# A change to a kernel

A Trainium2 kernel in Tile. Each change is traced through the code before it is run; then its result is given, and at the end why.

## The inputs

From the reference program:

~~~python
D_MODEL = 1024
BATCH = 1
SEQ = 512
DEPTH = 2
GLA_HEADS = 4
GLA_DK = D_MODEL // (4 * GLA_HEADS)
GLA_DV = D_MODEL // (2 * GLA_HEADS)
GLA_GATE_RANK = 16
GLA_GATE_TEMP = 16.0
GLA_CHUNK = 64
MOBA_HEADS = 8
MOBA_DH = D_MODEL // (2 * MOBA_HEADS)
MOBA_BLOCK = 256
MOBA_TOPK = 3
MOBA_QCHUNK = 32
CONV_CH = D_MODEL // 2
CONV_K = 3
POOL_CH = D_MODEL // 2
POOL_WINDOWS = (2, 4, 8, 16)
POOL_GROUP = POOL_CH // len(POOL_WINDOWS)
D_FF = 4 * D_MODEL
EPS = 1e-6
GLA_QK = GLA_HEADS * GLA_DK
GLA_V = GLA_HEADS * GLA_DV
MOBA_W = MOBA_HEADS * MOBA_DH
EVEN_SPLITS = (GLA_QK, GLA_QK, GLA_V, GLA_V, GLA_GATE_RANK, MOBA_W, MOBA_W, MOBA_W)
EVEN_IN = sum(EVEN_SPLITS)
ODD_SPLITS = (CONV_CH, CONV_CH, CONV_CH, POOL_CH)
ODD_IN = sum(ODD_SPLITS)
N_EVEN = (DEPTH + 1) // 2
N_ODD = DEPTH // 2
kernel_name = "hybrid_gla_moba_conv_pool_trunk"
_drawn_inputs = setup_inputs
def setup_inputs(seed: int = 0) -> dict:
    key = jax.random.key(seed)
    ks = jax.random.split(key, 16)
    f32 = jnp.float32
    def nrm(k, shape, fan_in):
        return jax.random.normal(k, shape, f32) * (fan_in ** -0.5)
    def gain(k, shape):
        return 1.0 + 0.02 * jax.random.normal(k, shape, f32)
    return {
        "x": jax.random.normal(ks[0], (BATCH, SEQ, D_MODEL), f32),
        "norm_mix": gain(ks[1], (DEPTH, D_MODEL)),
        "norm_mlp": gain(ks[2], (DEPTH, D_MODEL)),
        "w_o": nrm(ks[3], (DEPTH, D_MODEL, D_MODEL), D_MODEL),
        "w1": nrm(ks[4], (DEPTH, D_MODEL, D_FF), D_MODEL),
        "w2": nrm(ks[5], (DEPTH, D_FF, D_MODEL), D_FF),
        "even_w_in": nrm(ks[6], (N_EVEN, D_MODEL, EVEN_IN), D_MODEL),
        "gla_w_gate2": nrm(ks[7], (N_EVEN, GLA_GATE_RANK, GLA_QK), GLA_GATE_RANK),
        "gla_b_gate": 0.1 * jax.random.normal(ks[8], (N_EVEN, GLA_QK), f32),
        "gla_out_norm": gain(ks[9], (N_EVEN, GLA_DV)),
        "moba_q_norm": gain(ks[10], (N_EVEN, MOBA_DH)),
        "moba_k_norm": gain(ks[11], (N_EVEN, MOBA_DH)),
        "odd_w_in": nrm(ks[12], (N_ODD, D_MODEL, ODD_IN), D_MODEL),
        "conv_w": nrm(ks[13], (N_ODD, CONV_K, CONV_CH), CONV_K),
        "pool_w": nrm(ks[14], (N_ODD, len(POOL_WINDOWS), POOL_GROUP, POOL_GROUP), POOL_GROUP),
        "pool_scale": gain(ks[15], (N_ODD, POOL_CH)),
    }
def setup_inputs(seed=0):
    import zlib
    import numpy as np
    out = dict(_drawn_inputs(seed))
    spreads = {}
    factors = {'gla_b_gate': 2.681,
     'gla_out_norm': 13.836,
     'moba_q_norm': 8.0,
     'moba_k_norm': 8.0,
     'pool_scale': 26.186,
     'norm_mlp': 4.692}
    for name, (base, spread) in spreads.items():
        noise = np.random.default_rng([zlib.crc32(name.encode()), seed]).standard_normal(out[name].shape)
        drawn = base * np.exp(spread * noise) if base else spread * noise
        out[name] = jnp.asarray(drawn.astype(out[name].dtype))
    for name, factor in factors.items():
        out[name] = (out[name] * factor).astype(out[name].dtype)
    return out
~~~

## The kernel

This version passes the check below.

~~~python
from contextlib import ExitStack
import concourse.bass as bass
import concourse.tile as tile
from concourse import mybir
from concourse._compat import with_exitstack
F32 = mybir.dt.float32
F32R = mybir.dt.float32r
U32 = mybir.dt.uint32
AF = mybir.ActivationFunctionType
ALU = mybir.AluOpType
AX = mybir.AxisListType
P = 128
S = 512
KT = 8
EPS = 1e-6
BIG = 1e30
WARM = 17
LAT = (5.5, 2.4, 3.2, 2.9, 2.2)
GLAT = (1.15, 1.0, 1.75, 1.4, 2.1)
V_MIX = 0
V_MLP = 16
V_GLAN = 32
V_PSC = 33
V_CONV = 37
V_QN = 49
V_KN = 50
V_CQ = 51
V_CK = 55
V_N = 59
C_ID = 0
C_ONE = 128
C_DIST = 256
C_RST = 768
C_ICNT = 1280
C_MASK = 1344
C_N = 1472
@with_exitstack
def kernel_body(
    ctx: ExitStack,
    tc: tile.TileContext,
    xT: bass.AP,
    w: bass.AP,
    vec: bass.AP,
    con: bass.AP,
    wglr: bass.AP,
    wg2: bass.AP,
    poolw: bass.AP,
    out: bass.AP,
):
    nc = tc.nc
    act, dve, pool, pe = nc.scalar, nc.vector, nc.gpsimd, nc.tensor
    cp = ctx.enter_context(tc.tile_pool(name="cp", bufs=1))
    wp = ctx.enter_context(tc.tile_pool(name="wp", bufs=4))
    np_ = ctx.enter_context(tc.tile_pool(name="np", bufs=2))
    ps = ctx.enter_context(
        tc.tile_pool(name="ps", bufs=2, space=bass.MemoryType.PSUM, reuse_waits="tile")
    )
    x = None
    kk = cp.tile([P, KT, S], F32R, tag="x", name="kk")
    A = cp.tile([P, 32, S], F32R, name="A")
    cn = cp.tile([P, C_N], F32, name="cn")
    vc = cp.tile([P, V_N], F32, name="vc")
    g2 = cp.tile([97, 256], F32, name="g2")
    eps_c = cp.tile([P, 1], F32, name="eps_c")
    one_c = cp.tile([P, 1], F32, name="one_c")
    act.preload_act_table_set("natural_log_exp_and_others")
    dve.memset(eps_c, EPS)
    dve.memset(one_c, 1.0)
    ones_r = cp.tile([P, P], F32R, name="ones_r")
    warm = cp.tile([P, 64], F32, name="warm")
    dve.memset(warm, 0.0)
    ident = cn[:, C_ID : C_ID + P]
    ones = cn[:, C_ONE : C_ONE + P]
    dist = cn[:, C_DIST : C_DIST + S]
    rst = cn[:, C_RST : C_RST + S]
    icnt = cn[:, C_ICNT : C_ICNT + 64].rearrange("p (g t) -> p g t", g=4)
    gmask = cn[:, C_MASK : C_MASK + P]
    def col(i, n=1):
        return vc[:, i : i + n]
    def mm_tile(name):
        return ps.tile([P, 2, S], F32, tag="mm", name=name, bufs=2)
    def m_tile(name, tag="tp"):
        return ps.tile([P, S], F32, tag=tag, name=name, bufs=2 if tag == "s" else 1)
    wcount = [0]
    ready = []
    AHEAD = 2
    def block_parts(n):
        i = wcount[0]
        wcount[0] += 1
        raw = wp.tile([P, 1024], F32, tag="raw", name=f"raw{i}", bufs=2)
        hi = wp.tile([P, 1024], F32R, tag="whi", name=f"whi{i}")
        lo = wp.tile([P, 1024], F32R, tag="wlo", name=f"wlo{i}")
        ready.append((hi, lo))
        for q in range(n):
            c = slice(q * 1024 // n, (q + 1) * 1024 // n)
            nc.sync.dma_start(raw[:, c], w[i, :, c])
            act.copy(hi[:, c], raw[:, c])
            dve.tensor_sub(lo[:, c], raw[:, c], hi[:, c].bitcast(F32))
            yield
    def emit_block():
        for _ in block_parts(1):
            pass
    def wblock():
        while len(ready) < AHEAD + 1 and wcount[0] < w.shape[0]:
            emit_block()
        return ready.pop(0)
    def mm3(o, w_hi, w_lo, a_hi, a_lo, start, stop, swap=False):
        if swap:
            w_hi, w_lo, a_hi, a_lo = a_hi, a_lo, w_hi, w_lo
        pe.matmul(o, w_hi, a_hi, start=start, stop=False)
        pe.matmul(o, w_hi, a_lo, start=False, stop=False)
        pe.matmul(o, w_lo, a_hi, start=False, stop=stop)
    def t_unit_g(name, acts):
        o = mm_tile(name)
        n = len(acts)
        for b in range(n // 4):
            hi, lo = wblock()
            hi = hi.rearrange("p (k n) -> p k n", k=4)
            lo = lo.rearrange("p (k n) -> p k n", k=4)
            for kk in range(4):
                k = b * 4 + kk
                for j in range(2):
                    c = slice(j * P, (j + 1) * P)
                    mm3(o[:, j, :], hi[:, kk, c], lo[:, kk, c], A[:, acts[k][0], :], A[:, acts[k][1], :],
                        k == 0, k == n - 1)
                if k < n - 1:
                    yield
        return o
    def drain(g):
        while True:
            try:
                next(g)
            except StopIteration as e:
                return e.value
    def t_unit(name, acts):
        return drain(t_unit_g(name, acts))
    def tok_g(name, evac):
        blocks = []
        for half in range(2):
            o = mm_tile(f"{name}{half}")
            for k in range(KT):
                if half == 0 and k % 2 == 0:
                    blocks.append(wblock())
                hi, lo = blocks[k // 2]
                c = slice((k % 2) * S, (k % 2 + 1) * S)
                for j in range(2):
                    t = slice((2 * half + j) * P, (2 * half + j + 1) * P)
                    mm3(o[:, j, :], hi[:, c], lo[:, c], A[:, k, t], A[:, 8 + k, t], k == 0, k == KT - 1, swap=True)
                if k == KT - 1:
                    evac(half, o)
                yield
    class Plan:
        def __init__(self, banks):
            self.free = {t: [0.0] * n for t, n in banks.items()}
            self.done = {}
            self.now = 0.0
        def due(self, st):
            name, cost, deps, bank, fn = st
            t = 0.0
            for d, lat in deps:
                if d not in self.done:
                    return None
                t = max(t, self.done[d] + lat)
            if bank is not None:
                tag, n, _ = bank
                if self.free[tag] is None:
                    return None
                t = max(t, sorted(self.free[tag])[n - 1])
            return t
        def take(self, st):
            name, cost, deps, bank, fn = st
            self.now += cost
            self.done[name] = self.now
            if bank is not None:
                tag, n, keep = bank
                fr = sorted(self.free[tag])
                self.free[tag] = fr[n:] + [self.now + keep] * n
            fn()
        def fill(self, gen):
            try:
                got = next(gen)
            except StopIteration:
                return False
            self.now += 1.3
            if got is not None:
                self.done[got] = self.now
            return True
        def run(self, steps, gen):
            steps = list(steps)
            more = True
            while steps:
                times = [self.due(st) for st in steps]
                pick = next((i for i, t in enumerate(times) if t is not None and t <= self.now), None)
                if pick is None:
                    if more:
                        more = self.fill(gen)
                        if more:
                            continue
                    pick = min((t, i) for i, t in enumerate(times) if t is not None)[1]
                    self.now = max(self.now, times[pick])
                self.take(steps.pop(pick))
    class Pump:
        def __init__(self, gen):
            self.gen, self.acc = gen, 0.0
        def __call__(self, n=1.0):
            self.acc += n
            while self.acc >= 1.0:
                self.acc -= 1.0
                next(self.gen, None)
        def rest(self):
            for _ in self.gen:
                pass
    def gain_rsqrt(out_, vp, n, y0, t):
        act.activation(y0, vp, AF.Ln, scale=1.0 / n, bias=eps_c)
        act.activation(y0, y0, AF.Exp, scale=-0.5)
        dve.scalar_tensor_tensor(t, y0, -0.5 / n, y0, op0=ALU.mult, op1=ALU.mult)
        dve.scalar_tensor_tensor(t, vp, n * EPS, t, op0=ALU.add, op1=ALU.mult)
        dve.scalar_tensor_tensor(out_, t, 1.5, y0, op0=ALU.add, op1=ALU.mult)
    H = [(k, 8 + k) for k in range(KT)]
    O = [(16 + k, 24 + k) for k in range(KT)]
    def split_h(k, gcol, src, c=slice(0, S)):
        act.activation(A[:, k, c], src[:, k, c], AF.Copy, scale=col(gcol + k))
        dve.scalar_tensor_tensor(
            A[:, 8 + k, c], src[:, k, c], col(gcol + k), A[:, k, c].bitcast(F32), op0=ALU.mult, op1=ALU.subtract
        )
    def sumsq(ss, k, name, src, first=False):
        sq = ss if k == 0 else np_.tile([P, S], F32, tag="nt", name=f"sq_{name}{k}")
        if first and k % 2 == 0:
            pool.tensor_mul(sq, src[:, k, :], src[:, k, :])
        else:
            act.activation(sq, src[:, k, :], AF.Square)
        if k > 0:
            (dve if first else pool).tensor_add(ss, ss, sq)
    def norm_rs(ss, name):
        o = m_tile(f"nps_{name}")
        hi, lo = (np_.tile([P, S], F32R, tag="nt", name=f"ss{i}_{name}") for i in range(2))
        act.copy(hi, ss)
        dve.tensor_sub(lo, ss, hi.bitcast(F32))
        pe.matmul(o, ones_r, hi, start=True, stop=False)
        pe.matmul(o, ones_r, lo, start=False, stop=True)
        y0 = np_.tile([P, S], F32, tag="nt", name=f"y0_{name}")
        t = np_.tile([P, S], F32, tag="nt", name=f"t_{name}")
        rs = np_.tile([P, S], F32, tag="rs", name=f"rs_{name}", bufs=1)
        gain_rsqrt(rs, o, 1024.0, y0, t)
        return rs
    def bc2(t):
        return t[:, None, :].to_broadcast([P, 2, S])
    def x_add(o, n):
        dve.tensor_add(x[:, 2 * n : 2 * n + 2, :], x[:, 2 * n : 2 * n + 2, :], o)
    class Norm:
        def __init__(self, name, gcol):
            self.name, self.gcol = name, gcol
            self.ss = np_.tile([P, S], F32, tag="ss", name=f"ss_{name}", bufs=1)
        def step(self, k):
            split_h(k, self.gcol, x)
            sumsq(self.ss, k, self.name, x)
        def rs(self):
            return norm_rs(self.ss, self.name)
    def mlp(l, nrm, nxt):
        with ExitStack() as c2:
            mp = c2.enter_context(tc.tile_pool(name=f"mp{l}", bufs=2, reuse_waits="tile"))
            E = mp.tile([P, 16, S], F32R, tag="E", name=f"E{l}", bufs=1)
            st = {}
            def aslot(f):
                i = f % 8
                if (f // 8) % 2 == 0:
                    return A[:, 16 + i, :], A[:, 24 + i, :]
                return E[:, i, :], E[:, 8 + i, :]
            def apair(f):
                i = f % 8
                if (f // 8) % 2 == 0:
                    return A[:, 16 + i : 18 + i, :], A[:, 24 + i : 26 + i, :]
                return E[:, i : i + 2, :], E[:, 8 + i : 10 + i, :]
            def m1(g):
                for q in range(4):
                    f = 8 * g + 2 * q
                    o = t_unit(f"m1_{l}_{f}", H)
                    if "rs" not in st:
                        st["rs"] = nrm.rs()
                    r = mp.tile([P, 2, S], F32, tag="r", name=f"r_{l}_{f}")
                    dve.scalar_tensor_tensor(r, o, 0.0, bc2(st["rs"]), op0=ALU.max, op1=ALU.mult)
                    act.activation(r, r, AF.Square)
                    hi, lo = apair(f)
                    act.copy(hi, r)
                    dve.tensor_sub(lo, r, hi.bitcast(F32))
            def last_unit(g, n):
                ws = [[t.rearrange("p (k n) -> p k n", k=4) for t in wblock()] for _ in range(2)]
                for j, c0, c1 in ((0, 0, S), (1, 0, S // 2), (1, S // 2, S)):
                    c = slice(j * P, (j + 1) * P)
                    row = 2 * n + j
                    o = m_tile(f"m2_{l}_{g}_{n}_{j}_{c0}", "tp" if c0 else "s")
                    for k in range(8):
                        hi, lo = ws[k // 4]
                        ah, al = aslot(8 * g + k)
                        mm3(o[:, c0:c1], hi[:, k % 4, c], lo[:, k % 4, c], ah[:, c0:c1], al[:, c0:c1], k == 0, k == 7)
                    dve.tensor_add(x[:, row, c0:c1], x[:, row, c0:c1], o[:, c0:c1])
                    nc.sync.dma_start(out[row * P : (row + 1) * P, c0:c1], x[:, row, c0:c1])
            def m2(g):
                for n in range(4):
                    if nxt is None and g == 3 and n == 3:
                        last_unit(g, n)
                        return
                    o = mm_tile(f"m2_{l}_{g}_{n}")
                    for b in range(2):
                        hi, lo = wblock()
                        hi = hi.rearrange("p (k n) -> p k n", k=4)
                        lo = lo.rearrange("p (k n) -> p k n", k=4)
                        for kk in range(4):
                            k = 4 * b + kk
                            ah, al = aslot(8 * g + k)
                            for j in range(2):
                                c = slice(j * P, (j + 1) * P)
                                mm3(o[:, j, :], hi[:, kk, c], lo[:, kk, c], ah, al, k == 0, k == 7)
                    x_add(o, n)
                    if g == 3:
                        for k in (2 * n, 2 * n + 1):
                            if nxt is not None:
                                nxt.step(k)
                            else:
                                nc.sync.dma_start(out[k * P : (k + 1) * P, :], x[:, k, :])
            m1(0)
            m1(1)
            m2(0)
            m1(2)
            m2(1)
            m1(3)
            m2(2)
            m2(3)
    def even_mixer(nrm, nxt):
        nonlocal x
        ops = ExitStack()
        kp = ops.enter_context(tc.tile_pool(name="kp", bufs=1, reuse_waits="tile"))
        gp = ops.enter_context(tc.tile_pool(name="gp", bufs=1, reuse_waits="tile"))
        ms = ExitStack()
        mp = ms.enter_context(tc.tile_pool(name="mb", bufs=2, reuse_waits="tile"))
        order = ExitStack()
        order.enter_context(tc.manual_schedule(engines={mybir.EngineType.PE}))
        wu = m_tile("warmup")
        for _ in range(WARM):
            pe.matmul(wu[0:64, 0:64], warm, warm, start=True, stop=True)
        xin = kp.tile([P, KT, S], F32, name="xin")
        h0, h1 = slice(0, S // 2), slice(S // 2, S)
        for k in range(KT):
            nc.sync.dma_start(xin[:, k, h0], xT[:, k, h0])
            if k == 0:
                nc.sync.dma_start(vc, vec)
            split_h(k, V_MIX, xin, h0)
            if k % 2 == 0:
                parts = block_parts(2)
            next(parts, None)
        next(parts, None)
        for k in range(KT):
            nc.sync.dma_start(xin[:, k, h1], xT[:, k, h1])
            split_h(k, V_MIX, xin, h1)
        nc.sync.dma_start(cn, con)
        pool.tensor_copy(ones_r, ones)
        nc.sync.dma_start(g2, wg2)
        wr = gp.tile([P, KT, 32], F32, name="wr")
        nc.sync.dma_start(wr, wglr)
        for k in range(KT):
            sumsq(nrm.ss, k, "n0", xin, True)
        tiny = kp.tile([P, 64], F32, name="tiny")
        rs_t = tiny[:, 0:4]
        rs2_t = tiny[:, 4:8]
        qg = tiny[:, 8:12]
        ksum = tiny[:, 12:16]
        pen = tiny[:, 16:32].rearrange("p (t h) -> p t h", t=2)
        for p in range(4):
            dve.tensor_mul(qg[:, p : p + 1], col(V_QN), col(V_CQ + p))
        va = xin[:, 0:4, :]
        q1 = xin[:, 4:6, :]
        kc = xin[:, 6, :].rearrange("p (a s t) -> p a s t", a=2, s=4)
        ra = xin[:, 7, :]
        halves = (slice(0, 64), slice(64, 128))
        kS = [(kk[:, 2 * p, :], kk[:, 2 * p + 1, :]) for p in range(4)]
        qS = [(A[:, 20 + p, :], A[:, 28 + p, :]) for p in range(4)]
        kL = [gp.tile([P, 2, S], F32R, tag=f"sl{r}", name=f"kl{r}") for r in range(2)]
        sls = {}
        vb = [A[:, i : i + 2, :].rearrange("p a (h d) -> p (a h) d", d=P) for i in (16, 18, 24, 26)]
        G = gp.tile([P, 2, S], F32, name="G")
        B = gp.tile([P, 2, S], F32, name="B")
        eb = gp.tile([P, 2, S], F32, name="eb")
        dec = gp.tile([P, 2, 4, 2], F32, name="dec")
        dec2 = gp.tile([P, 2, 4], F32, name="dec2")
        blast = gp.tile([P, 16], F32, name="blast")
        held = {}
        def hold(which):
            def f(half, o):
                held[which, half] = o
            return f
        def qk_norm(which, half):
            o = held[which, half]
            nm = f"{which}{half}"
            sm = kp.tile([P, 4, 16], F32, tag="sm", name=f"sm_{nm}", bufs=2)
            v, y0, tt, f = (sm[:, i, :].rearrange("p (t h) -> p t h", t=2) for i in range(4))
            for j in range(2):
                sq = mp.tile([P, S], F32, tag="pt", name=f"sq_{nm}{j}", bufs=6)
                act.activation(sq, o[:, j, :], AF.Square)
                dve.tensor_reduce(v[:, j, :], sq.rearrange("p (h d) -> p h d", d=64), axis=AX.X, op=ALU.add)
            hh = slice(2 * half, 2 * half + 2)
            dve.tensor_mul(v, v, rs2_t[:, hh, None].to_broadcast([P, 2, 8]))
            gain_rsqrt(f, v, 64.0, y0, tt)
            dve.tensor_mul(f, f, rs_t[:, hh, None].to_broadcast([P, 2, 8]))
            kns = []
            for j in range(2):
                kn = mp.tile([P, S], F32, tag="pt", name=f"kn_{nm}{j}", bufs=6)
                dve.tensor_mul(
                    kn.rearrange("p (h d) -> p h d", d=64),
                    o[:, j, :].rearrange("p (h d) -> p h d", d=64),
                    f[:, j, :, None].to_broadcast([P, 8, 64]),
                )
                kns.append(kn)
            held[which, half] = kns
        def qk_turn(which, ps_):
            for p in ps_:
                tp = m_tile(f"tp_{which}{p}", "s")
                for t in range(4):
                    pe.transpose(tp[:, t * P : (t + 1) * P], held[which, t // 2][t % 2][:, p * P : (p + 1) * P], ident)
                if which == "k":
                    dve.tensor_reduce(ksum[:, p : p + 1], tp[:, 0:256], axis=AX.X, op=ALU.add)
                for h in range(2):
                    a, b = halves[h], halves[1 - h]
                    if which == "k":
                        hi, lo, gain = kS[p][h][a, :], kL[p // 2][a, p % 2, :], vc[a, V_KN : V_KN + 1]
                    else:
                        hi, lo, gain = qS[p][h][a, :], qS[p][h][b, :], qg[a, p : p + 1]
                    act.activation(hi, tp[a, :], AF.Copy, scale=gain)
                    dve.scalar_tensor_tensor(lo, tp[a, :], gain, hi.bitcast(F32), op0=ALU.mult, op1=ALU.subtract)
                    if which == "k":
                        pool.tensor_copy(kS[p][h][b, :], hi)
        def vb_evac(half, o):
            for j in range(2):
                t = 2 * half + j
                o8 = o[:, j, :].rearrange("p (h d) -> p h d", d=64)
                act.activation(vb[t][:, :, 0:64], o8, AF.Copy, scale=rs_t[:, t : t + 1])
                dve.scalar_tensor_tensor(vb[t][:, :, 64:128], o8, rs_t[:, t : t + 1],
                                         vb[t][:, :, 0:64].bitcast(F32), op0=ALU.mult, op1=ALU.subtract)
        def proj():
            yield from tok_g("kb", hold("k"))
            yield from tok_g("qb", hold("q"))
            yield from tok_g("vb", vb_evac)
        pj = Pump(proj())
        pj(14)
        rp = m_tile("rs_tp", "s")
        for t in range(4):
            pe.matmul(rp[:, t : t + 1], nrm.ss[:, t * P : (t + 1) * P], ones[:, 0:1], start=True, stop=True)
        gain_rsqrt(rs_t, rp[:, 0:4], 1024.0, tiny[:, 32:36], tiny[:, 36:40])
        dve.tensor_mul(rs2_t, rs_t, rs_t)
        qk_norm("k", 0)
        pj(2)
        rs = nrm.rs()
        qk_norm("k", 1)
        pool.tensor_mul(wr, wr, vc[:, V_MIX : V_MIX + KT, None].to_broadcast([P, KT, 32]))
        o = m_tile("glr", "av")
        for k in range(KT):
            j = k % 3
            pe.matmul(o[32 * j : 32 * j + 32, :], wr[:, k, :], xin[:, k, :], start=k < 3, stop=k >= KT - 3)
        glr = np_.tile([97, S], F32, tag="nt", name="glr")
        pool.memset(glr, 1.0)
        dve.tensor_mul(glr[0:96, :], o[0:96, :], rs[0:96, :])
        pj(6)
        qk_turn("k", (0, 1))
        pj(2)
        qk_norm("q", 0)
        pj(1)
        qk_turn("k", (2, 3))
        pj(7)
        qk_norm("q", 1)
        for p in range(2):
            z = m_tile(f"z{p}", ("tp", "av")[p])
            pe.matmul(z, g2[:, p * P : (p + 1) * P], glr, start=True, stop=True)
            act.activation(G[:, p, :], z, AF.Abs)
            act.activation(G[:, p, :], G[:, p, :], AF.Exp, scale=-1.0)
            act.activation(G[:, p, :], G[:, p, :], AF.Ln, bias=one_c)
            dve.scalar_tensor_tensor(G[:, p, :], z, 0.0, G[:, p, :], op0=ALU.min, op1=ALU.subtract)
            dve.tensor_tensor_scan(B[:, p, :], rst, G[:, p, :], 0.0, op0=ALU.mult, op1=ALU.add)
        act.activation(eb, B, AF.Exp, scale=1.0 / 16.0)
        act.activation(G, B, AF.Exp, scale=-1.0 / 16.0)
        b4 = B.rearrange("p a (c t) -> p (a c) t", t=64)
        eb4 = eb.rearrange("p a (c t) -> p (a c) t", t=64)
        dve.tensor_copy(dec.rearrange("p a s c -> p (a s c)"), eb4[:, :, 63])
        dve.tensor_mul(dec2, dec[:, :, :, 0], dec[:, :, :, 1])
        dve.tensor_copy(blast, b4[:, :, 63])
        pool.tensor_sub(b4, blast[:, :, None].to_broadcast([P, 16, 64]), b4)
        act.activation(B, B, AF.Exp, scale=1.0 / 16.0)
        pool.tensor_mul(eb, eb, bc2(rs))
        pool.tensor_mul(G, G, bc2(rs))
        pool.tensor_mul(B, B, bc2(rs))
        pj(4)
        qk_turn("q", (0, 1))
        pj(4)
        qk_turn("q", (2, 3))
        km = kp.tile([P, 8, 2], F32R, name="km")
        kf = kp.tile([P, 4, 2], F32, name="kf")
        dve.tensor_scalar(ksum, ksum, col(V_KN), None, op0=ALU.mult)
        dve.tensor_mul(ksum, ksum, col(V_CK, 4))
        for h in range(2):
            a, b = halves[h], halves[1 - h]
            dve.tensor_copy(kf[a, :, h], ksum[a, :])
            dve.tensor_copy(kf[b, :, h], ksum[a, :])
        kf8 = kf.rearrange("p a h -> p (a h)")
        act.copy(km[:, :, 0], kf8)
        dve.tensor_sub(km[:, :, 1], kf8, km[:, :, 0].bitcast(F32))
        pj(4)
        gps = m_tile("gate", "av")
        for p in range(4):
            pj(1)
            for t in range(2):
                for h in range(2):
                    c = t * 16 + 4 * p + 2 * h
                    pe.matmul(gps[:, c : c + 2], qS[p][h][:, (2 + t) * P : (3 + t) * P], km[:, 2 * p + h, :], start=True,
                              stop=True)
        g4 = gps[:, 0:32].rearrange("p (t a h u) -> p t a h u", t=2, a=4, u=2)
        p3 = pen.rearrange("p t (a h) -> p t a h", a=4)
        dve.tensor_copy(p3, g4[:, :, :, :, 0])
        dve.tensor_add(p3, p3, g4[:, :, :, :, 1])
        dve.tensor_scalar(pen, pen, 0.0, 0.0, op0=ALU.mult, op1=ALU.is_equal)
        dve.tensor_scalar(pen, pen, -BIG, BIG, op0=ALU.mult, op1=ALU.add)
        def c4(t):
            return t.rearrange("p a (s c t) -> p a s c t", c=2, t=64)
        q2, k1, k2 = eb, G, B
        def va_evac(half, o):
            for j in range(2):
                t = 2 * half + j
                act.activation(va[:, t, :], o[:, j, :], AF.Copy, scale=rs_t[:, t : t + 1])
        def ra_g(r2):
            o = yield from t_unit_g(f"ra{r2}", H)
            assert held["s"] >= 4 * r2 + 3
            sls[r2] = gp.tile([P, 2, S], F32, tag=f"sl{r2}", name=f"sl{r2}")
            for j in range(2):
                s1 = sls[r2][:, j, :]
                dve.tensor_mul(ra, o[:, j, :], rs)
                act.activation(s1, ra, AF.Exp, scale=-1.0)
                act.activation(s1, s1, AF.Ln, bias=one_c)
                act.activation(s1, s1, AF.Exp, scale=-1.0)
                pool.tensor_mul(s1, s1, ra)
            yield f"ra{r2}"
        def fill():
            q = yield from t_unit_g("qa", H)
            dve.scalar_tensor_tensor(q1, q, 0.125, eb, op0=ALU.mult, op1=ALU.mult)
            for p in range(2):
                pool.tensor_copy(c4(q2)[:, p, :, 0, :], c4(q1)[:, p, :, 0, :])
                pool.tensor_mul(c4(q2)[:, p, :, 1, :], c4(q1)[:, p, :, 1, :],
                                dec[:, p, :, 0, None].to_broadcast([P, 4, 64]))
            yield
            kk_ = yield from t_unit_g("ka", H)
            dve.tensor_mul(k1, kk_, G)
            dve.tensor_mul(k2, kk_, B)
            for p in range(2):
                pool.tensor_copy(kc[:, p], c4(k2)[:, p, :, 0, :])
                pool.tensor_mul(c4(k2)[:, p, :, 0, :], kc[:, p], dec[:, p, :, 1, None].to_broadcast([P, 4, 64]))
            yield
            yield from tok_g("va", va_evac)
            held["proj"] = True
            yield from ra_g(0)
            yield from ra_g(1)
            for n in range(4):
                o = yield from t_unit_g(f"wob{n}", O[4:8])
                x_add(o, n)
                yield
        fg = fill()
        hs = {}
        def s_step(h, g):
            p, hh = divmod(h, 2)
            slope = 2.0 ** -(h + 1)
            r = slice(64 * hh, 64 * hh + 64)
            for i in (2 * g, 2 * g + 1):
                n = (i + 1) * P
                nm = f"{h}_{i}"
                s_ = m_tile(f"s_{nm}", "s")
                m = max(n, 256)
                qs = qS[p][hh][:, i * P : (i + 1) * P]
                pe.matmul(s_[:, :m], qs, kS[p][hh][:, :m], start=True, stop=False)
                pe.matmul(s_[:, :m], qs[r, :], kL[p // 2][r, p % 2, :m], start=False, stop=True)
                held["s"] = h
                pt = mp.tile([P, S], F32, tag="pt", name=f"p_{nm}", bufs=6)
                ac = mp.tile([P, 4], F32, tag="ac", name=f"ac_{nm}", bufs=10)
                d0 = dist[:, 384 - P * i : 512]
                if i < 2:
                    dve.tensor_tensor_reduce(pt[:, :n], d0, s_[:, :n], slope, 3e38, op0=ALU.add, op1=ALU.min,
                                             accum_out=ac[:, 1:2])
                else:
                    dp = mp.tile([P, 256], F32, tag="dp", name=f"dp_{nm}", bufs=2)
                    pool.tensor_scalar(dp, d0[:, :256], pen[:, i - 2, h : h + 1], None, op0=ALU.add)
                    dve.tensor_tensor_reduce(pt[:, 256:n], d0[:, 256:n], s_[:, 256:n], slope, 3e38, op0=ALU.add,
                                             op1=ALU.min, accum_out=ac[:, 0:1])
                    dve.tensor_tensor_reduce(pt[:, :256], dp, s_[:, :256], slope, ac[:, 0:1], op0=ALU.add,
                                             op1=ALU.min, accum_out=ac[:, 1:2])
                act.activation(pt[:, :n], pt[:, :n], AF.Exp, scale=-1.0, bias=ac[:, 1:2], accum_out=ac[:, 2:3])
                dve.reciprocal(ac[:, 3:4], ac[:, 2:3])
                dve.tensor_scalar(pt[:, :n], pt[:, :n], ac[:, 3:4], None, op0=ALU.mult)
                hs[h, i] = pt
        def t_step(h, g, jj):
            tp = m_tile(f"ptp_{h}_{g}{jj}")
            w_ = 512 if jj < g else 384
            c = 0
            spans = []
            for j in (2 * jj, 2 * jj + 1):
                c0 = c
                for i in (2 * g, 2 * g + 1):
                    if i >= j:
                        pe.transpose(tp[:, c : c + P], hs[h, i][:, j * P : (j + 1) * P], ident)
                        c += P
                spans.append((j, c0, c))
            th = mp.tile([P, 2, S], F32R, tag="th", name=f"th_{h}_{g}{jj}", bufs=3)
            act.copy(th[:, 0, :w_], tp[:, :w_])
            dve.tensor_sub(th[:, 1, :w_], tp[:, :w_], th[:, 0, :w_].bitcast(F32))
            hs[h, g, jj] = th, spans
        def a_step(h, g, jj):
            p, hh = divmod(h, 2)
            if g == 0:
                hs["av"] = m_tile(f"av{h}", "av")
                if hh == 0:
                    hs["of"] = mp.tile([P, S], F32, tag="of", name=f"of{p}")
            av = hs["av"]
            th, spans = hs[h, g, jj]
            for j, c0, c1 in spans:
                q0 = (2 * g + 2) * P - (c1 - c0)
                for u in range(2):
                    pe.matmul(av[:, q0 : (2 * g + 2) * P], vb[j][:, h, :], th[:, u, c0:c1], start=j == 0 and u == 0,
                              stop=j == 2 * g + 1 and u == 1)
            if g == 1 and jj == 1:
                r = slice(64 * hh, 64 * hh + 64)
                of = hs["of"]
                lo_ = mp.tile([64, S], F32, tag="lo", name=f"lo{h}", bufs=1)
                act.copy(lo_, av[64:128, :])
                dve.tensor_add(of[r, :], av[0:64, :], lo_)
                if hh == 1:
                    act.copy(A[:, 16 + 4 + p, :], of)
                    dve.tensor_sub(A[:, 24 + 4 + p, :], of, A[:, 16 + 4 + p, :].bitcast(F32))
        pj.rest()
        plan = Plan({"s": 2, "tp": 1, "av": 1})
        LS, LT, LA, LV, LB = LAT
        at = []
        def add_s(h, g):
            k = 2 * h + g - 3
            deps = [(("T", k // 2, k % 2, k % 2), 0.0)] if k >= 0 else []
            at.append((("S", h, g), 0.45 if g == 0 else 0.75, deps, ("s", 2, LB), lambda: s_step(h, g)))
        def add_t(h, g, jj):
            at.append((("T", h, g, jj), 0.4, [(("S", h, g), LS)], ("tp", 1, LT), lambda: t_step(h, g, jj)))
        def add_a(h, g, jj):
            deps = [(("T", h, g, jj), LA)]
            if g == 0 and h > 0:
                deps.append((("A", h - 1, 1, 1), LV))
            if g == 1:
                deps.append((("A", h, 0, 0) if jj == 0 else ("A", h, 1, 0), 0.0))
            at.append((("A", h, g, jj), 0.45 if g == 0 else 0.75, deps, None, lambda: a_step(h, g, jj)))
        add_s(0, 0)
        add_s(0, 1)
        for h in range(8):
            add_t(h, 0, 0)
            if h < 7:
                add_s(h + 1, 0)
            add_a(h, 0, 0)
            add_t(h, 1, 0)
            if h < 7:
                add_s(h + 1, 1)
            add_a(h, 1, 0)
            add_t(h, 1, 1)
            add_a(h, 1, 1)
        plan.run(at, fg)
        ms.close()
        x = cp.tile([P, KT, S], F32, tag="x", name="x")
        for k in range(KT):
            nc.gpsimd.dma_start(x[:, k, :], xT[:, k, :])
        gl = ops.enter_context(tc.tile_pool(name="gl", bufs=1, reuse_waits="tile"))
        atts = []
        sts = []
        for p in range(2):
            a = gl.tile([P, 2, 2, P], F32, name=f"att{p}")
            pool.memset(a, 0.0)
            atts.append(a)
            st = gl.tile([P, 2, 2, P], F32, name=f"st{p}")
            pool.memset(st, 0.0)
            sts.append(st)
        items = [(s, p) for s in range(4) for p in range(2)]
        gt = {}
        def g_att(n):
            s, p = items[n]
            sc = slice(s * P, (s + 1) * P)
            for h in range(2):
                r = slice(64 * h, 64 * h + 64)
                ap_ = m_tile(f"att_{n}{h}", "s")
                m = s * P + 64
                pe.matmul(ap_[0:64, 0:64], k1[r, p, s * P : m], q1[r, p, s * P : m], start=True, stop=True)
                pe.matmul(ap_[64:128, 0:P], k1[r, p, m : m + 64], q1[r, p, sc], start=True, stop=True)
                pe.matmul(ap_[0:64, 64:128], kc[r, p, s, :], q1[r, p, m : m + 64], start=True, stop=True)
                dve.copy_predicated(atts[p][:, s % 2, h, :], gmask.bitcast(U32), ap_[:, 0:P])
        def g_kt(n):
            s, p = items[n]
            if s == 3:
                return
            kt = m_tile(f"kt_{n}")
            pe.transpose(kt[:, 0:P], k2[:, p, s * P : (s + 1) * P], ident)
            gt["ks", n] = gl.tile([P, P], F32, tag="ks", name=f"ks_{n}", bufs=2)
            act.copy(gt["ks", n], kt[:, 0:P])
        def g_ds(n):
            s, p = items[n]
            if s == 3:
                return
            ks_ = gt["ks", n]
            dp_ = m_tile(f"ds_{n}")
            for h in range(2):
                pe.matmul(dp_[64 * h : 64 * h + 64, 0:P], ks_[:, 64 * h : 64 * h + 64],
                          va[:, s, (2 * p + h) * P : (2 * p + h + 1) * P], start=True, stop=True)
            for h in range(2):
                r = slice(64 * h, 64 * h + 64)
                dve.scalar_tensor_tensor(sts[p][r, (s + 1) % 2, h, :], sts[p][r, s % 2, h, :], dec2[r, p, s : s + 1],
                                         dp_[r, 0:P], op0=ALU.mult, op1=ALU.add)
        def g_o(n):
            s, p = items[n]
            op = m_tile(f"o_{n}", "av")
            for h in range(2):
                hc = slice(h * P, (h + 1) * P)
                vs = va[:, s, (2 * p + h) * P : (2 * p + h + 1) * P]
                if s > 0:
                    pe.matmul(op[:, hc], sts[p][:, s % 2, h, :], q2[:, p, s * P : (s + 1) * P], start=True, stop=False)
                pe.matmul(op[:, hc], vs, atts[p][:, s % 2, h, :], start=s == 0, stop=True)
            ob_ = gl.tile([P, 256], F32, tag="ob", name=f"ob_{n}", bufs=4)
            sq = gl.tile([P, 256], F32, tag="osq", name=f"osq_{n}", bufs=4)
            act.activation(sq, op[:, 0:256], AF.Square)
            act.copy(ob_, op[:, 0:256])
            gt["o", n] = ob_, sq
        def g_ov(n):
            s, p = items[n]
            sc = slice(s * P, (s + 1) * P)
            ob_, sq = gt["o", n]
            y0 = gl.tile([P, 256], F32, tag="oy0", name=f"oy0_{n}", bufs=2)
            vp = m_tile(f"ov_{n}", "av")
            pe.matmul(vp[:, 0:256], ones, sq, start=True, stop=True)
            gain_rsqrt(y0, vp[:, 0:256], 128.0, y0, sq)
            pool.tensor_mul(ob_, ob_, y0)
            ob3 = ob_.rearrange("p (h t) -> p h t", h=2)
            dve.scalar_tensor_tensor(ob3, ob3, col(V_GLAN), sls[p][:, :, sc], op0=ALU.mult, op1=ALU.mult)
            act.copy(A[:, 16 + 2 * p : 18 + 2 * p, sc], ob3)
            dve.tensor_sub(A[:, 24 + 2 * p : 26 + 2 * p, sc], ob3, A[:, 16 + 2 * p : 18 + 2 * p, sc].bitcast(F32))
        while "proj" not in held:
            plan.fill(fg)
        GA, GK, GS, GO, GV = GLAT
        gla = []
        for n in range(8):
            def add(name, cost, deps, bank, fn, n=n):
                gla.append(((name, n), cost, deps, bank, lambda: fn(n)))
            d = [(("DS", n - 2), GS)] if n > 1 else []
            add("ATT", 0.65, [(("O", n - 4), 0.0)] if n > 3 else [], ("s", 2, GA), g_att)
            if n < 6:
                add("KT", 0.11, [], ("tp", 1, GK), g_kt)
                add("DS", 0.43, [(("KT", n), GK)] + ([(("O", n - 2), 0.0)] if n > 1 else []), ("tp", 1, GS), g_ds)
            add("O", 0.87, [(("ATT", n), GA)] + d + ([(("OV", n - 4), 0.0)] if n > 3 else []), ("av", 1, GO), g_o)
            add("OV", 0.43, [(("O", n), GO), (f"ra{n % 2}", 5.0)], ("av", 1, GV), g_ov)
        plan.run(gla, fg)
        for _ in fg:
            pass
        woa = [t_unit_g(f"woa{n}", O[0:4]) for n in range(4)]
        for n in (0, 0, 1, 1):
            next(woa[n])
        for n in range(4):
            x_add(drain(woa[n]), n)
            nxt.step(2 * n)
            nxt.step(2 * n + 1)
        order.close()
        ops.close()
    def odd_mixer(nrm, nxt):
        with ExitStack() as c2:
            op = c2.enter_context(tc.tile_pool(name="op", bufs=1, reuse_waits="tile"))
            pw = op.tile([P, 4, P], F32, name="pw")
            pwh = op.tile([P, 4, P], F32R, name="pwh")
            pwl = op.tile([P, 4, P], F32R, name="pwl")
            nc.scalar.dma_start(pw, poolw)
            act.copy(pwh, pw)
            dve.tensor_sub(pwl, pw, pwh.bitcast(F32))
            rs = None
            phs = []
            for g2_ in range(2):
                o = t_unit(f"u{g2_}", H)
                if rs is None:
                    rs = nrm.rs()
                    rs2 = op.tile([P, S], F32, name="rs2")
                    dve.tensor_mul(rs2, rs, rs)
                for j in range(2):
                    g = 2 * g2_ + j
                    PAD = 16
                    u = op.tile([P, PAD + S], F32, tag="u", name=f"u_{g}", bufs=2)
                    pool.memset(u[:, 0:PAD], 0.0)
                    dve.tensor_mul(u[:, PAD:], o[:, j, :], rs)
                    cur, d = u, 1
                    for lv in range(g + 1):
                        nx = op.tile([P, PAD + S], F32, tag="us", name=f"us_{g}_{lv}", bufs=3)
                        pool.memset(nx[:, 0:PAD], 0.0)
                        dve.tensor_add(nx[:, PAD:], cur[:, PAD:], cur[:, PAD - d : PAD + S - d])
                        cur, d = nx, 2 * d
                    pd = op.tile([P, S], F32, tag="pd", name=f"pd_{g}", bufs=2)
                    dve.scalar_tensor_tensor(pd, cur[:, PAD:], 1.0 / d, u[:, PAD:], op0=ALU.mult, op1=ALU.subtract)
                    dve.tensor_mul(pd[:, 0:16], cur[:, PAD : PAD + 16], icnt[:, g, :])
                    dve.tensor_sub(pd[:, 0:16], pd[:, 0:16], u[:, PAD : PAD + 16])
                    ph = op.tile([P, 2, S], F32R, name=f"ph_{g}")
                    act.copy(ph[:, 0, :], pd)
                    dve.tensor_sub(ph[:, 1, :], pd, ph[:, 0, :].bitcast(F32))
                    phs.append(ph)
            def pool_mm(g):
                ph = phs[g]
                m = m_tile(f"pm{g}", "s")
                mm3(m, pwh[:, g, :], pwl[:, g, :], ph[:, 0, :], ph[:, 1, :], True, True)
                act.activation(A[:, 16 + 4 + g, :], m, AF.Copy, scale=col(V_PSC + g))
                dve.scalar_tensor_tensor(A[:, 24 + 4 + g, :], m, col(V_PSC + g),
                                         A[:, 16 + 4 + g, :].bitcast(F32), op0=ALU.mult, op1=ALU.subtract)
            for c in range(2):
                o = t_unit(f"cg{c}", H)
                for g in (2 * c, 2 * c + 1):
                    pool_mm(g)
                cg = op.tile([P, 2, S], F32, tag="cg", name=f"cg_{c}", bufs=2)
                dve.tensor_mul(cg, o, bc2(rs2))
                o = t_unit(f"xc{c}", H)
                z = op.tile([P, 2, S + 2], F32, tag="z", name=f"z_{c}", bufs=2)
                pool.memset(z[:, :, 0:2], 0.0)
                dve.tensor_mul(z[:, :, 2:], cg, o)
                y = op.tile([P, 2, S], F32, tag="y", name=f"y_{c}", bufs=2)
                for j in range(2):
                    ch = 2 * c + j
                    cw = [col(V_CONV + 3 * ch + i) for i in range(3)]
                    act.activation(y[:, j, :], z[:, j, 2:], AF.Copy, scale=cw[2])
                    dve.scalar_tensor_tensor(y[:, j, :], z[:, j, 1 : S + 1], cw[1], y[:, j, :], op0=ALU.mult,
                                             op1=ALU.add)
                    dve.scalar_tensor_tensor(y[:, j, :], z[:, j, 0:S], cw[0], y[:, j, :], op0=ALU.mult, op1=ALU.add)
                pool.tensor_mul(y, y, bc2(rs))
                o = t_unit(f"bg{c}", H)
                dve.tensor_mul(y, y, o)
                act.copy(A[:, 16 + 2 * c : 18 + 2 * c, :], y)
                dve.tensor_sub(A[:, 24 + 2 * c : 26 + 2 * c, :], y, A[:, 16 + 2 * c : 18 + 2 * c, :].bitcast(F32))
            for n in range(4):
                x_add(t_unit(f"wo1_{n}", O[4:8] + O[0:4]), n)
                nxt.step(2 * n)
                nxt.step(2 * n + 1)
    n0 = Norm("n0", V_MIX)
    n1 = Norm("n1", V_MLP)
    even_mixer(n0, n1)
    n2 = Norm("n2", V_MIX + 8)
    mlp(0, n1, n2)
    n3 = Norm("n3", V_MLP + 8)
    odd_mixer(n2, n3)
    mlp(1, n3, None)
def _t_block(np, w, k0, n0, width):
    per = 1024 // width
    return w[k0 : k0 + per * P, n0 : n0 + width].reshape(per, P, width).transpose(1, 0, 2).reshape(P, 1024)
def _pair(np, blocks, w, ks, n0):
    for k0 in ks:
        blocks.append(_t_block(np, w, k0, n0, 256))
def _layout(np, i):
    x = i["x"]
    we, wodd = i["even_w_in"][0], i["odd_w_in"][0]
    w_o, w1, w2 = i["w_o"], i["w1"], i["w2"]
    qa, ka, va, ra, glr, qb, kb, vb = 0, 256, 512, 1024, 1536, 1552, 2064, 2576
    blocks = []
    def tok(n0):
        for b in range(4):
            blocks.append(_t_block(np, we, 256 * b, n0, 512))
    def mlp(l):
        def m1(g):
            for q in range(4):
                _pair(np, blocks, w1[l], (0, 512), (8 * g + 2 * q) * P)
        def m2(g):
            for n in range(4):
                _pair(np, blocks, w2[l], (1024 * g, 1024 * g + 512), 256 * n)
        m1(0), m1(1), m2(0), m1(2), m2(1), m1(3), m2(2), m2(3)
    tok(kb), tok(qb), tok(vb)
    _pair(np, blocks, we, (0, 512), qa)
    _pair(np, blocks, we, (0, 512), ka)
    tok(va)
    _pair(np, blocks, we, (0, 512), ra)
    _pair(np, blocks, we, (0, 512), ra + 256)
    for n in range(4):
        _pair(np, blocks, w_o[0], (512,), 256 * n)
    for n in range(4):
        _pair(np, blocks, w_o[0], (0,), 256 * n)
    mlp(0)
    bg, cg, xc, u = 0, 512, 1024, 1536
    for r in range(2):
        _pair(np, blocks, wodd, (0, 512), u + 256 * r)
    for c in range(2):
        for b in (cg, xc, bg):
            _pair(np, blocks, wodd, (0, 512), b + 256 * c)
    for n in range(4):
        _pair(np, blocks, w_o[1], (512, 0), 256 * n)
    mlp(1)
    w = np.stack(blocks)
    h = np.arange(8)
    cq = np.repeat(-np.exp2(h - 2.0), 64).reshape(4, P).T
    ck = np.repeat(-np.exp2(2.0 - h) / 256.0, 64).reshape(4, P).T
    vec = np.concatenate(
        [
            i["norm_mix"].reshape(16, P).T,
            i["norm_mlp"].reshape(16, P).T,
            i["gla_out_norm"].T,
            i["pool_scale"].reshape(4, P).T,
            i["conv_w"][0].reshape(3, 4, P).transpose(2, 1, 0).reshape(P, 12),
            np.tile(i["moba_q_norm"].T, (2, 1)),
            np.tile(i["moba_k_norm"].T, (2, 1)),
            cq.astype(x.dtype),
            ck.astype(x.dtype),
        ],
        axis=1,
    )
    p = np.arange(P)[:, None]
    m = np.arange(S)[None, :]
    dist = np.where(m - 384 > p, BIG, p - (m - 384))
    t = np.arange(16)
    icnt = np.concatenate([1.0 / np.minimum(t + 1, wd) for wd in (2, 4, 8, 16)])
    mask = np.where(np.arange(P)[None, :] >= p, 1.0, 0.0)
    con = np.concatenate(
        [
            np.eye(P),
            np.ones((P, P)),
            dist,
            np.tile(np.where(np.arange(S) % 64 == 0, 0.0, 1.0), (P, 1)),
            np.tile(icnt, (P, 1)),
            mask,
        ],
        axis=1,
    ).astype(x.dtype)
    return {
        "xT": x[0].T.reshape(KT, P, S).transpose(1, 0, 2),
        "w": w,
        "vec": vec,
        "con": con,
        "wglr": np.pad(we[:, glr : glr + 16].reshape(KT, P, 16).transpose(1, 0, 2), ((0, 0), (0, 0), (0, 16))),
        "wg2": np.concatenate([np.pad(i["gla_w_gate2"][0], ((0, 16), (0, 0)))] * 3 + [i["gla_b_gate"]], axis=0),
        "poolw": i["pool_w"][0].transpose(1, 0, 2),
    }
def kernel(**inputs):
    import numpy as _np
    import concourse.bacc as _bacc
    import concourse.tile as _tile
    from concourse import mybir as _mybir
    from concourse.bass_utils import run_bass_kernel_spmd as _run
    inputs = {k: _np.asarray(a) for k, a in inputs.items()}
    nc = _bacc.Bacc("TRN2", target_bir_lowering=False, num_devices=1)
    arrays, args = {}, []
    for name, a in _layout(_np, inputs).items():
        a = _np.ascontiguousarray(a)
        arrays[f"in_{name}_dram"] = a
        args.append(
            nc.dram_tensor(f"in_{name}_dram", a.shape, _mybir.dt.from_np(a.dtype), kind="ExternalInput").ap()
        )
    args.append(
        nc.dram_tensor("out_0_dram", (1024, S), _mybir.dt.from_np(_np.dtype("float32")), kind="ExternalOutput").ap()
    )
    with _tile.TileContext(nc) as tc:
        kernel_body(tc, *args)
    r = _run(nc, [arrays], core_ids=[0])
    return _np.ascontiguousarray(r.results[0]["out_0_dram"].T)[None]
~~~

## The check

Each version is built for the chip and then run in the instruction-level simulator with its race detector on. The run must end, and the outputs must be finite and agree with the reference within bounds. A version can fail by a data race, a semaphore race, a deadlock, NaN or inf, wrong values, a read of memory that it has not written, or a refusal by the build. The simulator fills memory that was never written with NaN and refuses most reads of bytes that still belong to an earlier tile. Tile gives a tile its slot at its first write; tiles of one tag take their slots in the order in which the code first writes them, while other ready work may be reordered; a deadlock over slots is found when the kernel is built.

## Change 1, to the kernel above

~~~diff
--- before.py
+++ after.py
@@ -15,8 +15,8 @@
 EPS = 1e-6
 BIG = 1e30
 WARM = 17
-LAT = (5.5, 2.4, 3.2, 2.9, 2.2)
-GLAT = (1.15, 1.0, 1.75, 1.4, 2.1)
+LAT = (4.56, 2.32, 3.03, 2.9, 2.44)
+GLAT = (1.08, 1.21, 1.37, 0.73, 2.1)
 V_MIX = 0
 V_MLP = 16
 V_GLAN = 32
@@ -678,14 +678,19 @@
         def g_att(n):
             s, p = items[n]
             sc = slice(s * P, (s + 1) * P)
+            m = s * P + 64
+            ap_ = m_tile(f"att_{n}", "s")
             for h in range(2):
                 r = slice(64 * h, 64 * h + 64)
-                ap_ = m_tile(f"att_{n}{h}", "s")
-                m = s * P + 64
-                pe.matmul(ap_[0:64, 0:64], k1[r, p, s * P : m], q1[r, p, s * P : m], start=True, stop=True)
-                pe.matmul(ap_[64:128, 0:P], k1[r, p, m : m + 64], q1[r, p, sc], start=True, stop=True)
-                pe.matmul(ap_[0:64, 64:128], kc[r, p, s, :], q1[r, p, m : m + 64], start=True, stop=True)
-                dve.copy_predicated(atts[p][:, s % 2, h, :], gmask.bitcast(U32), ap_[:, 0:P])
+                c = h * P
+                pe.matmul(ap_[0:64, c : c + 64], k1[r, p, s * P : m], q1[r, p, s * P : m], start=True, stop=True)
+                pe.matmul(ap_[64:128, c : c + P], k1[r, p, m : m + 64], q1[r, p, sc], start=True, stop=True)
+                pe.matmul(ap_[0:64, c + 64 : c + P], kc[r, p, s, :], q1[r, p, m : m + 64], start=True, stop=True)
+            dve.copy_predicated(
+                atts[p][:, s % 2, :, :],
+                gmask.bitcast(U32)[:, None, :].to_broadcast([P, 2, P]),
+                ap_[:, 0 : 2 * P].rearrange("p (h t) -> p h t", h=2),
+            )
         def g_kt(n):
             s, p = items[n]
             if s == 3:
@@ -726,7 +731,7 @@
             sc = slice(s * P, (s + 1) * P)
             ob_, sq = gt["o", n]
             y0 = gl.tile([P, 256], F32, tag="oy0", name=f"oy0_{n}", bufs=2)
-            vp = m_tile(f"ov_{n}", "av")
+            vp = m_tile(f"ov_{n}", "s")
             pe.matmul(vp[:, 0:256], ones, sq, start=True, stop=True)
             gain_rsqrt(y0, vp[:, 0:256], 128.0, y0, sq)
             pool.tensor_mul(ob_, ob_, y0)
@@ -742,12 +747,12 @@
             def add(name, cost, deps, bank, fn, n=n):
                 gla.append(((name, n), cost, deps, bank, lambda: fn(n)))
             d = [(("DS", n - 2), GS)] if n > 1 else []
-            add("ATT", 0.65, [(("O", n - 4), 0.0)] if n > 3 else [], ("s", 2, GA), g_att)
+            add("ATT", 0.65, [(("O", n - 4), 0.0)] if n > 3 else [], ("s", 1, GA), g_att)
             if n < 6:
                 add("KT", 0.11, [], ("tp", 1, GK), g_kt)
                 add("DS", 0.43, [(("KT", n), GK)] + ([(("O", n - 2), 0.0)] if n > 1 else []), ("tp", 1, GS), g_ds)
             add("O", 0.87, [(("ATT", n), GA)] + d + ([(("OV", n - 4), 0.0)] if n > 3 else []), ("av", 1, GO), g_o)
-            add("OV", 0.43, [(("O", n), GO), (f"ra{n % 2}", 5.0)], ("av", 1, GV), g_ov)
+            add("OV", 0.43, [(("O", n), GO), (f"ra{n % 2}", 5.0)], ("s", 1, GV), g_ov)
         plan.run(gla, fg)
         for _ in fg:
             pass
~~~

### Trace

1. The diff, hunk by hunk.
- Hunk 1: `LAT` and `GLAT` get new numbers. They feed only `Plan`, so they move the issue order of the attention and GLA steps.
- Hunk 2: `g_att` takes one PSUM tile `att_{n}` of tag "s" in place of two. Head 0 goes to columns 0:128 and head 1 to columns 128:256. One `copy_predicated` over [128, 2, 128] with a broadcast mask replaces two.
- Hunk 3: `vp` in `g_ov` moves from tag "av" (bufs=1) to tag "s" (bufs=2).
- Hunk 4: the plan entries follow: ATT takes ("s", 1, GA), OV takes ("s", 1, GV).

2. Size of `ap_`. `m_tile` gives `[P, S]` fp32, 512 × 4 = 2048 bytes a partition, exactly one bank. Columns 0:256 are bytes 0 to 1023, so both heads now write the same bank. The banks in total stay at "mm" 2 × 2, "s" 2, "tp" 1, "av" 1 = 8, with no growth.

3. The six matmuls for n = 0 (s = 0, p = 0, m = 64), in issue order.
- M1: `k1[0:64, 0, 0:64]` × `q1[0:64, 0, 0:64]` into partitions 0:64, columns 0:64.
- M2: `k1[0:64, 0, 64:128]` × `q1[0:64, 0, 0:128]` into partitions 64:128, columns 0:128.
- M3: `kc[0:64, 0, 0, :]` × `q1[0:64, 0, 64:128]` into partitions 0:64, columns 64:128.
- M4: `k1[64:128, 0, 0:64]` into partitions 0:64, columns 128:192.
- M5: `k1[64:128, 0, 64:128]` into partitions 64:128, columns 128:256.
- M6: `kc[64:128, 0, 0, :]` into partitions 0:64, columns 192:256.
For n = 3 (s = 1, p = 1, m = 192) and n = 7 (s = 3, p = 1, m = 448, keys 384:448 and 448:512) the partition ranges are identical and all column ranges stay within 512.

4. Do the written bits spoil the values? Each matmul has `start=True, stop=True`. The Trainium skill, page "PSUM — Partial Sum Buffer", states that the first-matmul flag clears the bits of the bank on the written quadrants but leaves the data. M4 clears the bits over the columns of M1 and M3, yet nothing accumulates there afterwards, so those values stay. All 128 × 256 elements are covered by M1 to M6 before the copy reads them.

5. Which row tile does each matmul use? The Trainium skill, page "TensorE: Matmul & The Clock Gate", states that the tile's row comes from the partition where the two operands start in SBUF, and that matmuls in distinct row groups run at the same time. With `r = slice(64 * h, 64 * h + 64)`, M1 to M3 contract over 64 partitions from 0 and M4 to M6 over 64 partitions from 64. These are two different row tiles.

6. Do the two row tiles meet in one bank × quadrant? M3 (row 0) writes quadrants 0 and 1 of the bank. M4 (row 64) is the next TensorE instruction and writes quadrants 0 and 1 of the same bank, at other columns. Starting and ending in program order does not prevent overlap: M4 may begin while M3 still streams its 64 columns. The PSUM page of the Trainium skill states that different row tiles must not access one bank at the same time, that software has to synchronise them, and that a different address in the same bank × quadrant still collides. With 64 fp32 columns a matmul, this is the case that raises the collision error.

7. What kept them apart before? The removed line `ap_ = m_tile(f"att_{n}{h}", "s")` stood inside the loop over h, so each head had its own tile and therefore its own bank. In the new loop no instruction of another engine lies between M3 and M4: the per-head `copy_predicated` has moved behind M6. Tile gives two TensorE instructions queue order only, so no data dependency adds a wait between M3 and M4. `tc.manual_schedule` for PE fixes the issue order and nothing more. The pair M3, M4 is unordered on one bank × quadrant, on each of the eight trips. M2 and M5 share quadrants 2 and 3 in the same way, with only M3 and M4 between them.

8. Does other code already mix row tiles in a bank? In `s_step` the first matmul uses all 128 partitions and the second, `qs[r, :]`, half of them, so their row groups overlap and they accumulate onto the same bytes. In `g_ds` the two matmuls contract over all 128 partitions and write partitions 0:64 and 64:128, which are column tiles in different quadrants. Neither is the pattern of step 6.

9. The merged copy. The output `atts[p][:, s % 2, :, :]` is [128, 2, 128] in SBUF, set to zero by `pool.memset(a, 0.0)`. The mask is `cn` columns 1344:1472 with a step of 0 over h, in SBUF from partition 0. The data is the single PSUM input. Shapes agree and the mask is the same for both heads. Whether the builder accepts a broadcast predicate for this instruction the Trainium skill does not say.

10. `vp` on tag "s". It is written by `pe.matmul(vp[:, 0:256], ones, sq, ...)` and read in `gain_rsqrt` by the `Ln` activation and by the second `scalar_tensor_tensor`, all inside `g_ov`. Likewise `ap_` has its only reader inside `g_att`. A slot of "s" is thus released by instructions issued in the same step. The ATT copy overwrites `atts[p][:, s % 2]`, last read by O of n − 4, and `[(("O", n - 4), 0.0)]` issues that earlier on PE. The fill generator uses tag "mm" only. No slot cycle forms.

11. The new latencies. Order between steps is held in part by the dependency lists, which are unchanged. DS(n) writes `sts[p][r, (s + 1) % 2]`, read by O(n − 2), and keeps that dependency. OV(n) depends on `ra{n % 2}`, so `sls[p]` exists by then. Tags "ob" and "osq" (bufs=4) are guarded by OV(n − 4). One timing-dependent item is `assert held["s"] >= 4 * r2 + 3`. `ra0` ends after 8 + 8 + 16 + 7 = 39 fills, about 51 units plus step costs, and `ra1` after 47 fills. With LS lowered from 5.5 to 4.56, heads advance faster per fill, which favours the assertion. The use of "pt" (bufs=6) is bounded by the dependency of S on T three groups back.

12. Weighing. The row-tile conflict of steps 5 to 7 is present on every trip of `g_att`, whatever the plan's order, and is first met at n = 0 between M3 and M4. A build refusal of the broadcast mask or a slot problem from the new order is only possible. The forecast is a PSUM bank conflict reported as a data race.

Verdict before the run: it fails with a data race (chance of passing: 10 in 100).

### Result

The version failed with a data race.

~~~text
PsumBankConflict: PSUM bank conflict (core 0): PE WRITE(att_0_1902) and the earlier PE WRITE(att_0_1902) both use PSUM bank 6, partitions 0-31, and nothing orders them: the earlier instruction is PE instruction #888 and engine PE is only synchronized with PE instructions through #863. PSUM collision: two Tensor Engine matmuls from different row tiles (stationary operands at SBUF partitions 0 and 64, tiling mode 64x64) write the same PSUM bank quadrant (partitions 0-63 and 0-63) without ordering. The PE array runs different row tiles of one tiling mode concurrently; on trn2 this is NRT error 1004 (PSUM_COLLISION) at 4 or more fp32 columns per matmul and silently wrong sums at 1-2 columns.
Prior Instruction I-1905 :  PE Matmult out=[dt.float32@att_0_1902_set+64:[[512, 64], [1, 64]]] in=[dt.float32@xin_111_set+2112:[[4096, 64], [1, 64]], dt.float32@xin_111_set+3072:[[4096, 64], [1, 64]]] start_tensor_calc=True stop_tensor_calc=True tile_size=(64, 64) tile_position=(0, 0) 
Current Instruction I-1906 :  PE Matmult out=[dt.float32@att_0_1902_set+128:[[512, 64], [1, 64]]] in=[dt.float32@xin_111_set+264192:[[4096, 64], [1, 64]], dt.float32@G_231_set+65536:[[1024, 64], [1, 64]]] start_tensor_calc=True stop_tensor_calc=True tile_size=(64, 64) tile_position=(64, 0) 
~~~

## Trying a fix

Steps 5 to 7 found it: I-1905 (row tile 0, `att_0_1902` offset 64) and I-1906 (row tile 64, offset 128) write bank 6, partitions 0-63, unordered. The one-bank `ap_` set it off. The heads need separate banks; a two-bank "mm" tile still permits one merged copy.

~~~diff
--- before.py
+++ after.py
@@ -680,15 +680,14 @@
             sc = slice(s * P, (s + 1) * P)
             m = s * P + 64
-            ap_ = m_tile(f"att_{n}", "s")
+            ap_ = mm_tile(f"att_{n}")
             for h in range(2):
                 r = slice(64 * h, 64 * h + 64)
-                c = h * P
-                pe.matmul(ap_[0:64, c : c + 64], k1[r, p, s * P : m], q1[r, p, s * P : m], start=True, stop=True)
-                pe.matmul(ap_[64:128, c : c + P], k1[r, p, m : m + 64], q1[r, p, sc], start=True, stop=True)
-                pe.matmul(ap_[0:64, c + 64 : c + P], kc[r, p, s, :], q1[r, p, m : m + 64], start=True, stop=True)
+                pe.matmul(ap_[0:64, h, 0:64], k1[r, p, s * P : m], q1[r, p, s * P : m], start=True, stop=True)
+                pe.matmul(ap_[64:128, h, 0:P], k1[r, p, m : m + 64], q1[r, p, sc], start=True, stop=True)
+                pe.matmul(ap_[0:64, h, 64:128], kc[r, p, s, :], q1[r, p, m : m + 64], start=True, stop=True)
             dve.copy_predicated(
                 atts[p][:, s % 2, :, :],
                 gmask.bitcast(U32)[:, None, :].to_broadcast([P, 2, P]),
-                ap_[:, 0 : 2 * P].rearrange("p (h t) -> p h t", h=2),
+                ap_[:, :, 0:P],
             )
         def g_kt(n):
@@ -748,5 +747,5 @@
                 gla.append(((name, n), cost, deps, bank, lambda: fn(n)))
             d = [(("DS", n - 2), GS)] if n > 1 else []
-            add("ATT", 0.65, [(("O", n - 4), 0.0)] if n > 3 else [], ("s", 1, GA), g_att)
+            add("ATT", 0.65, [(("O", n - 4), 0.0)] if n > 3 else [], None, g_att)
             if n < 6:
                 add("KT", 0.11, [], ("tp", 1, GK), g_kt)
~~~

Index h now selects a bank, so the row tiles never share one. PSUM stays at eight banks. The fill generator holds at most one unfinished "mm" tile between yields, leaving the second slot for ATT, whose reader is issued in the same step. With bank None the plan may issue ATT earlier, but O of n - 4 still guards `atts`. The remaining risk is the merged copy's broadcast mask and two-bank source, not yet shown to run; a pass is likely. Chance of passing: 87 in 100.

The patched version passed the check.

The pass confirms that the merged `copy_predicated` with its broadcast mask builds, reads two banks and gives right values; the patched version was not run on a chip. It cures the fault: each head's row tile has a bank of its own. It gives up the single-bank tile and the "s" entry for ATT: ATT now shares tag "mm" with the fill generator, a wait that `None` hides from `Plan`. The new `LAT`, `GLAT` and `vp` lines passed, though untested alone.

## Why change 1 failed

The rule stands in the Trainium skill, page "PSUM — Partial Sum Buffer": different row tiles must not write one bank at once, and software has to order them. The original kernel issued the same six matmuls, protected by one tile, and so one bank, per head.

A chip would be harmed: with 64 fp32 columns a matmul, page and message both give error 1004.

The trace in hindsight. Steps 5 to 7 decided it, and they hold: two row tiles from `r`, one bank, disjoint bytes, queue order only.

The first run reached the simulator, so the build accepted the broadcast mask doubted in step 9, the assertion of step 11 held, and no slot deadlock arose (step 10). Step 11's claim that lower LS favours the assertion was a guess. The values of the merged copy were first shown right by the patched version, from a two-bank source. The second pair of step 7, M2 and M5, was never reported, and in the patched version it too writes separate banks.

To carry over. When matmul outputs from separate PSUM tiles are packed into one tile, list for each matmul the start partition of its operands and the bank and quadrants it writes: two with different row tiles of one tiling mode, the same bank and a shared quadrant collide even on disjoint columns, unless a TensorE wait that covers the earlier matmul or an explicit drain lies between them.
